# A change to a kernel

A Trainium2 kernel in raw Bass. Each change is traced through the code before it is run; then its result is given, and at the end why.

## The inputs

From the reference program:

~~~python
D_MODEL = 1024
BATCH = 1
SEQ = 256
DEPTH = 2
N_MEM = 256
HEAD_DIM = 64
ROPE_THETA = 500000.0
ROPE_FRACTION = 4
RMS_EPS = 1e-6
NEG_INF = -1e30
TINY = 1e-20
DSA_HEADS = 8
DSA_IDX_HEADS = 8
DSA_IDX_DIM = 32
DSA_TOPK = 256
DSA_QBLOCK = 128
MOBA_HEADS = 8
MOBA_BLOCK = 256
MOBA_TOPK = 3
MOBA_QBLOCK = 32
NSA_HEADS = 16
NSA_GROUPS = 4
NSA_CMP_LEN = 32
NSA_CMP_STRIDE = 16
NSA_SEL_LEN = 64
NSA_SEL_TOPK = 16
NSA_WINDOW = 512
NSA_QBLOCK = 32
NSA_FORCE = 1e4
MEM_HEADS = 4
MEM_HEAD_DIM = 128
D_FF = ((8 * D_MODEL + 3 * 256 - 1) // (3 * 256)) * 256
AB_SIZES = (DSA_HEADS * HEAD_DIM, HEAD_DIM, HEAD_DIM, DSA_IDX_HEADS * DSA_IDX_DIM, DSA_IDX_DIM, DSA_IDX_HEADS, MOBA_HEADS * HEAD_DIM, MOBA_HEADS * HEAD_DIM, MOBA_HEADS * HEAD_DIM)
AB_WIDTH = sum(AB_SIZES)
AB_MIX_WIDTH = (DSA_HEADS + MOBA_HEADS) * HEAD_DIM
C_SIZES = (NSA_HEADS * HEAD_DIM,) + (NSA_GROUPS * HEAD_DIM,) * 6 + (NSA_HEADS * 3,)
C_WIDTH = sum(C_SIZES)
C_MIX_WIDTH = NSA_HEADS * HEAD_DIM
def setup_inputs(seed=0):
    out = dict(first_inputs(seed))
    for name, value in second_inputs(seed + 1).items():
        if name != "x":
            out[name + "_2"] = value
    return out
def setup_inputs(seed=0):
    import zlib
    import numpy as np
    out = dict(_drawn_inputs(seed))
    spreads = {}
    factors = {'norm_mem': 8.0,
     'norm_mem_src': 7.384,
     'dsa_q_norm': 8.0,
     'dsa_k_norm': 8.0,
     'moba_q_norm': 8.0,
     'moba_k_norm': 8.0,
     'nsa_q_norm': 8.0,
     'nsa_kcmp_norm': 8.0,
     'nsa_ksel_norm': 8.0,
     'nsa_kwin_norm': 8.0,
     'nsa_cmp_pos_k': 7.731,
     'mem_q_norm': 8.0,
     'mem_k_norm': 8.0,
     'gm_ln_b_2': 20.39,
     'mla_q_norm_g_2': 8.0,
     'mla_kv_norm_g_2': 4.918,
     'hg_norm_g_2': 23.431,
     'ffn_norm_g_2': 3.654,
     'gm_ln_g_2': 8.0,
     'gm_b_s_2': 2.682,
     'ff_conv_b_2': 8.0}
    for name, (base, spread) in spreads.items():
        noise = np.random.default_rng([zlib.crc32(name.encode()), seed]).standard_normal(out[name].shape)
        drawn = base * np.exp(spread * noise) if base else spread * noise
        out[name] = jnp.asarray(drawn.astype(out[name].dtype))
    for name, factor in factors.items():
        out[name] = (out[name] * factor).astype(out[name].dtype)
    return out
~~~

## The kernel

This version passes the check below. Parts that the changes do not touch are left out, as marked.

~~~python
from contextlib import ExitStack
import numpy as np
import concourse.bass as bass
from concourse import mybir
F32 = mybir.dt.float32
I32 = mybir.dt.int32
ALU = mybir.AluOpType
ACT = mybir.ActivationFunctionType
AX_X = mybir.AxisListType.X
P = 128
TOK = 256
TT = TOK // P
# ... lines 13 to 26 left out
FT = FF // P
GM_INNER, GM_GROUPS = 2048, 8
# ... lines 29 to 43 left out
def make_plan():
# ... lines 45 to 54 left out
    for i in range(LAYERS2):
        if i % 3 == 0:
            plan += [Linear(f"gm_v{i}", "V", DK, 16, "act"), Linear(f"gm_u{i}", "S", DK, 16, "act"),
                     Linear(f"gm_out{i}", "S", 16, DK, "dve")]
# ... lines 59 to 70 left out
    tile = group = pairs = 0
    freed = {"dve": 0, "act": 0}
    who, used, counts = [], [], [0, 0]
    for lin in plan:
        lin.tile0, lin.g0 = tile, group
# ... lines 76 to 84 left out
        if lin.kind == "S":
# ... lines 86 to 89 left out
            elif lin.name.startswith("gm_u"):
# ... lines 91 to 102 left out
            if lin.name.startswith("gm_out"):
                lin.ktiles = [(0, 4), (4, 3), (7, 1)]
            lin.pairs, lin.at = [], {}
            lin.pair0 = counts[grows]
            at = tile
            for kind, ns in lin.units:
                for n in ns:
                    lin.at[n] = group + len(places)
                    if kind != "pair":
                        places.append([(group + len(places)) % 2])
                        direct = lin.name == "hg_f" or lin.name.startswith("gm_u") or lin.name.startswith("up") and n == 0
                        engines.append("act" if direct else "dve")
                if kind == "pair":
                    lin.pairs.append((ns, at, group + len(places)))
                    places.append(PAIRS[pairs % 2])
                    engines.append("dve")
                    pairs += 1
                at += lin.K * len(ns)
            counts[grows] += len(lin.pairs)
        lin.groups = len(places)
# ... lines 123 to 128 left out
    last, waits = {}, []
# ... lines 130 to 146 left out
PLAN, FREER, TILES, USED, BANK_WAITS = make_plan()
# ... lines 148 to 189 left out
HID, TM, QT = 0, 5632, 11008
QRT, KT, KWT, OT, PB, PT, MEMS = QT + 2048, QT + 4096, QT + 6144, QT + 7168, QT + 9216, QT + 10752, QT + 11776
ARENA = MEMS + 2 * DK * TOK
def build(nc, stream, adaw_d, crow_d, xin, memin, cols_d, rows_d, gmrows_d, gmws_d, cmpw_d, consts_d, pos_d, out_d):
    with ExitStack() as ctx:
# ... lines 195 to 202 left out
        arena = sb("arena", [P, ARENA])
# ... lines 204 to 253 left out
        downW = [[view(TM + 1024 + m * FT // 2 * P, FT // 2, P) for m in range(3)] + [view(at, FT // 2, P)]
# ... lines 255 to 260 left out
        gm_uW, gm_outW = view(QT + 6144, 2, 4, DK // 2, P), [view(QT + 6144 + DK * P * m, DK, P) for m in range(4)]
# ... lines 262 to 276 left out
        gm_u = view(HID, GM_INNER // P, TOK)
# ... lines 278 to 296 left out
        def add_units(tag, pairs, make):
            first = len(units)
            for pair in range(pairs):
# ... lines 300 to 356 left out
        U_MLA = add_units("mla", 4, mla_unit)
        def pair_jobs(c0, n, dst, d0):
            out = []
            for i in range(0, n, 2):
                m = min(2, n - i)
                out.append(dict(srcs=[tm[:, t, c0 + P * (i + j):c0 + P * (i + j + 1)] for j in range(m)
                                      for t in range(TT)], dst=dst[:, d0 + i:d0 + i + m, :]))
            return out
        turn_sets, n_turn = {}, [0]
        def add_turns(name, jobs):
            turn_sets[name] = (n_turn[0], jobs)
            n_turn[0] += len(jobs)
        dupk = view(HID + 1600, TT, 2 * HD)
        dupi = view(HID + 1856, TT, 4 * IDX_DIM)
        dupn = view(OT, TT, 8, 2 * HD)
        dupr = view(HID + 768, TT, 2 * HD)
        add_turns("idx", [dict(srcs=[tm[:, t, AB_IQ + P * j:AB_IQ + P * j + P] for j in range(2) for t in range(TT)],
                               dst=qrT[:, 0:2, :]),
                          dict(srcs=[dupi[:, t, :] for t in range(TT)], dst=qrT[:, 2:3, :])])
        add_turns("ab0", pair_jobs(AB_Q, 4, qT, 0) + [dict(srcs=[dupk[:, t, :] for t in range(TT)], dst=kT[:, 0:1, :])])
        add_turns("ab1", pair_jobs(AB_BQ, 4, qT, 4))
        add_turns("ab2", pair_jobs(AB_BK, 4, kT, 1))
        for i in range(2):
            add_turns(f"memk{i}", pair_jobs(0, 4, kT, 0))
            add_turns(f"memq{i}", pair_jobs(1024, 4, qT, 0))
            if i == 0:
                add_turns("nsa_c", pair_jobs(NS_KC, 4, qrT, 0))
                add_turns("nsa_q", pair_jobs(NS_Q, 8, qT, 0))
                add_turns("nsa_k", [dict(srcs=[dupn[:, t, g + j, :] for j in range(2) for t in range(TT)],
                                         dst=(kT if g < 4 else kwT)[:, g % 4:g % 4 + 2, :]) for g in range(0, 8, 2)])
                add_turns("nsa_qr", pair_jobs(NS_Q, 8, qrT, 0))
        add_turns("mla_q", pair_jobs(0, 2, view(HID, 3, TOK), 0))
        add_turns("mla_kv", [dict(srcs=[tm[:, t, 256:384] for t in range(TT)], dst=view(HID, 3, TOK)[:, 2:3, :])])
        add_turns("mla_kr", [dict(srcs=[dupr[:, t, :] for t in range(TT)], dst=krT.unsqueeze(1))])
        add_turns("mla_qr", pair_jobs(512, 4, qrT, 0))
        NORMS = {}
        for name in (["mix0", "mem", "mem0", "ffn0", "mix1", "mem1", "ffn1"]
                     + [f"{n}2_{i}" for i in range(LAYERS2) for n in ("mix", "ffn")] + ["final"]):
            NORMS[name] = len(NORMS)
        H_DONE, n_h = {}, 0
        for name in NORMS:
            if name != "mem":
                H_DONE[name] = n_h
                n_h += TT * DK
        SHIFTED = {}
        for i in range(LAYERS2):
            for n in ("mix", "ffn"):
                SHIFTED[f"{n}2_{i}"] = len(SHIFTED)
        WHOLE = ("mix0", "mem")
        ROOTS, SQUARES, ADDED, TAILS = {}, {}, {}, {}
        n_root = n_square = n_added = n_tail = 0
        for name in NORMS:
            ROOTS[name], SQUARES[name], ADDED[name], TAILS[name] = n_root, n_square, n_added, n_tail
            n_root += 1 if name in WHOLE else TT
            n_square += DK if name in WHOLE else DK + TAIL
            n_added += 0 if name in WHOLE else DK - TAIL - 1 + TT
            n_tail += 0 if name in WHOLE else TAIL
        SOURCE = {"mem0": "ab_out", "ffn0": "memo0", "mix1": "down0", "mem1": "nsa_out", "ffn1": "memo1",
                  "mix2_0": "down1", "final": f"cdown{LAYERS2 - 1}"}
        for i in range(LAYERS2):
            SOURCE[f"ffn2_{i}"] = (f"gm_out{i}", "mla_o", "hg_o")[i % 3]
            if i:
                SOURCE[f"mix2_{i}"] = f"cdown{i - 1}"
        HALF_FREED = {}
        for name, source in SOURCE.items():
            lin = PLAN[source]
            for n in range(TAIL):
                HALF_FREED[FREER[lin.g0 + lin.groups - TAIL + n][1]] = TAILS[name] + n + 1
        MOVING_SUMS, n_sums = {}, 0
        for lin in PLAN.values():
            if lin.kind == "V":
                MOVING_SUMS[lin.name] = n_sums
                n_sums += 1
            if lin.kind == "S" and not lin.name.startswith("gm_u") and lin.name != "hg_q":
                MOVING_SUMS[lin.name] = n_sums
                n_sums += len(lin.ktiles)
        DOWN_GROUP = [lin.g0 + p + 1 for lin in PLAN.values() if lin.kind == "S" and not lin.grows
                      for p in range(len(lin.pairs))]
        UP_PAIRS = [(t, g, lin.name) for lin in PLAN.values() if lin.kind == "S" and lin.grows
                    for _, t, g in lin.pairs]
        def up_own(q):
            name = UP_PAIRS[q][2][:2]
            return [{"gm": gm_uW, "hg": hg_W}.get(name, upW)[:, q % 2, m] for m in range(4)]
        def down_own(name):
            return gm_outW if name.startswith("gm_out") else downW[name != "down0"]
        FIRST = {}
        for g, place in enumerate(USED):
            if len(place) > 1:
                FIRST[g] = len(FIRST) + 1
        hg_first = [0] + [2 + 4 * lv for lv in range(9)]
        block = ctx.enter_context(nc.Block())
        @block.gpsimd
        def _(pool):
            def rows(n, name, at):
                o, w = ROWS[name]
                pool.dma_start(rowt[:, at:at + w], rows_d[:, o:o + w]).then_inc(sem("rows_in"), 16)
                return at + w
            def ada_tiles(first, last):
                for n in range(first, last):
                    if n >= ADA_RING:
                        pool.wait_ge(sem("ada_done"), n - ADA_RING + 1)
                    pool.dma_start(adat[:, n % ADA_RING, :], adaw_d[n]).then_inc(sem(f"ada_in{n % ADA_RING}"), 16)
            def gm_rows(j):
                pool.wait_ge(sem("gm_free"), 1 + j)
                pool.dma_start(view(QT, GMROW), gmrows_d[j]).then_inc(sem("gm_in"), 16)
                pool.dma_start(gm_ws, gmws_d[j]).then_inc(sem("gm_in"), 16)
            pool.wait_ge(sem("slab_in1"), 16)
            pool.dma_start(crow[:, :], crow_d).then_inc(sem("crow_in"), 16)
            rows(0, "ab", 0)
            pool.wait_ge(sem("rows_in"), 16)
            pool.wait_ge(sem("rows_used0"), 1)
            rows(2, "memk0", rows(1, "memq0", 0))
            pool.wait_ge(sem("rows_in"), 48)
            pool.wait_ge(sem("rows_used1"), 1)
            rows(4, "kcmp", rows(3, "nsa", 0))
            pool.wait_ge(sem("rows_in"), 80)
            ada_tiles(0, ADA_T // 2 + ADA_RING)
            pool.wait_ge(sem("hid_free"), 1)
            pool.dma_start(view(HID, 2 * CMP_LEN * HD + 2 * HD), cmpw_d).then_inc(sem("cmpw_in"), 16)
            pool.wait_ge(sem("cmpw_in"), 16)
            pool.wait_ge(sem("rows_used2"), 1)
            rows(6, "memk1", rows(5, "memq1", 0))
            pool.wait_ge(sem("rows_in"), 112)
            pool.wait_ge(sem("rows_used3"), 1)
            rows(7, "mla", 0)
            pool.wait_ge(sem("rows_in"), 128)
            gm_rows(0)
            ada_tiles(ADA_T // 2 + ADA_RING, 3 * ADA_T + ADA_RING)
            pool.wait_ge(sem("h_done"), H_DONE["mix2_2"] + TT * DK)
            nc.gpsimd.memset(view(2048 * 4, 4096), 0.0)
            nc.gpsimd.memset(hg_K2[:, :, :], 0.0)
            nc.gpsimd.memset(hg_a[:, 0:2, :, :], 0.0).then_inc(sem("hg_zero"), 1)
            pool.wait_ge(sem("freed_dve"), FREER[PLAN["hg_q"].g0 + PLAN["hg_q"].groups - 1][1])
            nc.gpsimd.memset(hg_Q2[:, :, :], 0.0).then_inc(sem("hg_zero"), 1)
            ada_tiles(3 * ADA_T + ADA_RING, 3 * ADA_T + 3 * ADA_RING)
            gm_rows(1)
            ada_tiles(3 * ADA_T + 3 * ADA_RING, LAYERS2 * ADA_T)
            pool.wait_ge(sem("gm_in"), 64)
        @block.tensor
        def _(pe):
            seen, released = [0], [0]
            def mm(out, lhsT, rhs, start, stop):
                return nc.tensor.matmul(out, lhsT, rhs, start=start, stop=stop)
            def tile(t, n=1):
                d = t // SLAB
                while seen[0] <= d:
                    pe.wait_ge(sem(f"slab_in{seen[0] % RING}"), 16 * (seen[0] // RING + 1))
                    seen[0] += 1
                at = t % (RING * SLAB) * P
                return ring[:, at:at + n * P]
            def release(ins, free, t):
                n = t // SLAB - released[0]
                if n > 0 and free:
                    ins.then_inc(sem("slab_used"), n)
                    released[0] += n
            def bank_free(g):
                for engine, n in BANK_WAITS[g].items():
                    if engine == "dve" and n in HALF_FREED:
                        pe.wait_ge(sem("x_half"), HALF_FREED[n])
                    else:
                        pe.wait_ge(sem("freed_" + engine), n)
            def linear(name, moving, ready=None, after=None, norm=None, head=0):
                lin = PLAN[name]
                t, g = lin.tile0, lin.g0
                tail = TAIL if norm is not None else 0
                def whole(n):
                    bank_free(g + n)
                    for k in range(lin.K):
# ... lines 525 to 614 left out
            def seven(name, moving, sums, ready, sums_done, norm=None, after=None):
# ... lines 616 to 634 left out
                def pair(p, t, g):
                    q = lin.pair0 + p
# ... lines 637 to 649 left out
                            pe.wait_ge(sem("up_summed"), q + 1)
                        else:
                            pe.wait_ge(sem("down_summed"), 4 * q + (m + 1 if p == 0 else 4))
# ... lines 653 to 839 left out
            def down(name, norm):
                def ready(at, k, half):
                    if name in ("down0", "down1"):
# ... lines 843 to 881 left out
            def body():
# ... lines 883 to 974 left out
                for i in range(LAYERS2):
                    hin = (lambda k: h[:, k, :])
                    if i % 3 == 0:
# ... lines 978 to 993 left out
                        seven(f"gm_u{i}", hin, upT[1], lambda at, k, half: None, MOVING_SUMS[f"gm_v{i}"] + 1,
                              None, mixes)
                        seven(f"gm_out{i}", lambda k: gm_u[:, k, :], gm_outT,
                              lambda at, k, half: pe.wait_ge(sem("gm_mixed"), GM_GROUPS * n3 + k // 2 + 1),
                              MOVING_SUMS[f"gm_out{i}"] + 3, f"ffn2_{i}")
# ... lines 999 to 1118 left out
        def _(act):
# ... lines 1120 to 1221 left out
            def conv(i):
                lin = PLAN[f"cup{i}"]
                paired = {ns[0]: g for ns, _, g in lin.pairs}
                tapped = sum(len(PLAN[f"cup{j}"].pairs) for j in range(i))
# ... lines 1226 to 1264 left out
            def body():
# ... lines 1266 to 1330 left out
                for i in range(LAYERS2):
                    if i % 3 == 0:
# ... lines 1333 to 1358 left out
                        lin = PLAN[f"gm_u{i}"]
                        deviations(0)
                        p = 0
                        for kind, ns in lin.units:
                            g = lin.at[ns[0]] if kind == "one" else lin.pairs[p][2]
                            if kind == "one":
                                act.wait_ge(sem("mm_done"), g + 1)
                                nc.scalar.activation(gm_u[:, ns[0], :], banks[USED[g][0]][:, 0:TOK], gelu
                                                     ).then_inc(sem("freed_act"), 1)
                            else:
# ... lines 1369 to 1371 left out
                                nc.scalar.activation(gm_u[:, ns[0]:ns[0] + 2, :].rearrange("p a t -> p (a t)"),
# ... lines 1373 to 1405 left out
                    else:
# ... lines 1407 to 1414 left out
                        for p, (ns, _, g) in enumerate(lin.pairs):
# ... lines 1416 to 1424 left out
                        for p, (_, _, g) in enumerate(PLAN["hg_q"].pairs):
# ... lines 1426 to 1463 left out
        def _(dve):
# ... lines 1465 to 1484 left out
            def residual(name, norm, gain, gate=None, between=None, ebuf=None, between_halves=None):
# ... lines 1486 to 1499 left out
                for p in range(len(lin.pairs) if lin.kind == "S" else 0):
                    for r in range(4):
                        if p + 1 < len(lin.pairs):
                            down_weights(name)
# ... lines 1504 to 1574 left out
                four_sums(base, DK // 2, up_own(q)).then_inc(sem("up_summed"), 1)
# ... lines 1576 to 1580 left out
            def down_weights(name):
                lin = PLAN[name]
                q, r = divmod(down_sums[0], 4)
                down_sums[0] += 1
                if q >= lin.pair0 + len(lin.pairs):
                    raise ValueError(name)
                if q:
                    dve.wait_ge(sem("down_read" if r < 3 else "mm_done"), 3 * (q - 1) + r + 1 if r < 3 else DOWN_GROUP[q - 1])
                if r >= 2:
                    dve.wait_ge(sem("down_summed"), 4 * q + r + 1 - 2 + (r == 3))
                base = lin.pairs[q - lin.pair0][1]
                weight_sum(base, lin.K // 2, down_own(name), (0, 2, 1, 3)[r]).then_inc(sem("down_summed"), 1)
# ... lines 1593 to 1701 left out
            def up_tiles(i, early=None):
# ... lines 1703 to 1735 left out
                for _ in range(4):
                    down_weights(f"down{i}")
            def conv(i):
                lin = PLAN[f"cup{i}"]
                paired = {ns[0]: g for ns, _, g in lin.pairs}
                tapped = sum(len(PLAN[f"cup{j}"].pairs) for j in range(i))
# ... lines 1742 to 1785 left out
                for _ in range(4):
                    down_weights(f"cdown{i}")
# ... lines 1788 to 1858 left out
            def body():
# ... lines 1860 to 2008 left out
                residual("down0", "mix1", col("norm_mix1", 0, DK), None, ada_tiles((2, 1, 1, 2, 1, 1, 2, 2, 1)), low)
# ... lines 2010 to 2087 left out
                for i in range(LAYERS2):
                    gate, gain = fin[:, 0, 0:DK], fin[:, 1, DK:2 * DK]
                    modulation(i, 1)
                    if i % 3 == 0:
                        n3 = i // 3
                        lin = PLAN[f"gm_v{i}"]
                        units_done = len(lin.panels) * n3
                        def panel_weights(u):
                            four_sums(lin.panels[u][0], DK, [panelW[u % 2][:, m] for m in range(4)]
                                      ).then_inc(sem("panel_summed"), 1)
                        def panel_out(u, g):
                            dve.wait_ge(sem("first_copied"), FIRST[g])
                            dve.wait_ge(sem("panel_mid"), units_done + u + 1)
                            dve.wait_ge(sem("gm_gelu"), 2 * (units_done + u))
                            second = pair56[:, :, :].rearrange("p b (s q) -> p (b s) q", q=TOK)[:, 1:3, :]
                            middle, last = (banks[b].rearrange("p (s q) -> p s q", q=TOK) for b in (7, 3))
                            link(V.tensor_tensor(wide[:, 0:5:4, :], second, wide[:, 7:8, :].broadcast_to([P, 2, TOK]),
                                                 ALU.add))
                            link(V.tensor_tensor(wide[:, 5:7, :], middle, wide[:, 4:5, :].broadcast_to([P, 2, TOK]),
                                                 ALU.add))
                            V.tensor_tensor(wide[:, 3, :], middle[:, 0, :], wide[:, 6, :], ALU.add
                                            ).then_inc(sem("panel_read"), 1)
                            dve.wait_ge(sem("mm_done"), g + 1)
                            V.tensor_tensor(wide[:, 1:3, :], last, wide[:, 5:7, :], ALU.add
                                            ).then_inc(sem("freed_dve"), 1)
                        dve.wait_ge(sem("h_done"), H_DONE[f"mix2_{i}"] + TT * DK)
                        moving_sums(h, upT[1], 0, DK // 2)
                        panel_weights(0)
                        dve.wait_ge(sem("gm_in"), 32 * (1 + n3))
                        link(V.tensor_tensor(gm_ws, gm_ws, const("tri").unsqueeze(1).broadcast_to(
                            [P, GM_GROUPS, P]), ALU.mult))
                        panel_weights(1)
                        for u, (_, g) in enumerate(lin.panels):
                            panel_out(u, g)
                            if u == 0:
                                panel_weights(2)
                        dve.wait_ge(sem("freed_act"), FREER[lin.g0 + TT - 1][1])
                        dve.wait_ge(sem("gm_gelu"), 2 * (units_done + len(lin.panels)))
                        total, mean, var, inv = (stat[:, 4, TT * j:TT * j + TT] for j in range(4))
                        link(V.tensor_reduce(total, stat[:, 3, 0:8].rearrange("p (t q) -> p t q", t=TT), AX_X, ALU.add))
                        V.tensor_scalar(mean, total, -1.0 / GM_INNER, None, ALU.mult).then_inc(sem("gm_mean"), 1)
                        up_weights()
                        up_weights()
                        dve.wait_ge(sem("gm_sq"), 4 * (1 + n3))
                        V.tensor_reduce(var, stat[:, 3, 8:12].rearrange("p (t q) -> p t q", t=TT), AX_X, ALU.add
                                        ).then_inc(sem("gm_var"), 1)
                        dve.wait_ge(sem("gm_root"), 1 + n3)
                        link(V.reciprocal(inv, var))
                        for t in range(TT):
                            link(V.scalar_tensor_tensor(gm_v[:, t, :], gm_v[:, t, :], mean[:, t:t + 1], gm_lng,
                                                        ALU.add, ALU.mult))
                            ins = V.scalar_tensor_tensor(gm_v[:, t, :], gm_v[:, t, :], inv[:, t:t + 1], gm_lnb,
                                                         ALU.mult, ALU.add)
                        ins.then_inc(sem("gm_v_normed"), 1)
                        lin = PLAN[f"gm_u{i}"]
                        def mixed(m):
                            j = GM_GROUPS * n3 + m
                            dve.wait_ge(sem("gm_mix"), j + 1)
                            if m >= 2:
                                dve.wait_ge(sem("gm_mixed"), j - 1)
                            s = banks[GM_MB[m % 2]][:, :].rearrange("p (a t) -> p a t", t=P)
                            V.tensor_tensor(gm_t2[:, m % 2], s, gm_bs[:, m, :].unsqueeze(1).broadcast_to(
                                [P, 2 * TT, P]), ALU.add).then_inc(sem("gm_mix_read"), 1)
                        def gated(m):
                            j = GM_GROUPS * n3 + m
                            dve.wait_ge(sem("gm_mix_read"), j + 1)
                            if 2 * m in GM_PAIRED:
                                dve.wait_ge(sem("gm_gated"), len(lin.pairs) * n3 + GM_PAIRED.index(2 * m) + 1)
                            else:
                                dve.wait_ge(sem("freed_act"), FREER[lin.at[2 * m + 1]][1])
                            u = gm_u[:, 2 * m:2 * m + 2, :].rearrange("p f (c t) -> p (f c) t", c=TT)
                            V.tensor_tensor(u, u, gm_t2[:, m % 2], ALU.mult).then_inc(sem("gm_mixed"), 1)
                        def mixed_sums(b):
                            j, w = PLAN[f"gm_out{i}"].ktiles[b]
                            dve.wait_ge(sem("gm_mixed"), GM_GROUPS * n3 + j + w)
                            moving_sums(gm_u, gm_outT, j, w)
                        for p, (_, _, g) in enumerate(lin.pairs):
                            if p >= 2:
                                dve.wait_ge(sem("gm_gated"), len(lin.pairs) * n3 + p - 1)
                            combined(g, high[:, p % 2]).then_inc(sem("freed_dve"), 1)
                            for m in ((0,), (1,), (2, 3), (4, 5), (6,))[p]:
                                mixed(m)
# ... lines 2170 to 2183 stand in the diff
                        sums = stat[:, 1, 0:2 * TT]
                        sq = view(HID + 1024, TT, 384)
                        dve.wait_ge(sem("rows_in"), 16 * 8)
                        for w, (name, a, b) in enumerate((("mla_q", 0, MLA_QR), ("mla_kv", MLA_QR, 384))):
                            lin = PLAN[name]
                            for t in range(TT):
                                dve.wait_ge(sem("mm_done"), lin.g0 + t + 1)
                                V.tensor_copy(tm[:, t, a:a + 256], banks[(lin.g0 + t) % 2][:, 0:256]
                                              ).then_inc(sem("freed_dve"), 1)
                                dve.wait_ge(sem("freed_dve"), FREER[lin.g0 + t][1])
                                s = sums[:, 2 * w + t:2 * w + t + 1]
                                link(V.tensor_tensor(sq[:, t, a:b], tm[:, t, a:b], tm[:, t, a:b], ALU.mult))
                                link(V.tensor_reduce(s, sq[:, t, a:b], AX_X, ALU.add))
                                V.tensor_scalar(s, s, 1.0 / (b - a), None, ALU.mult).then_inc(sem("mla_sums"), 1)
                                if w and t == 0:
                                    rotate_at(0, tm[:, 0, 384:448], 1, MLA_ROPE, MLA_ROPE, 12, view(PB, 1024))
                                dve.wait_ge(sem("mla_root"), 2 * w + t + 1)
                                link(V.reciprocal(s, s))
                                ins = V.scalar_tensor_tensor(tm[:, t, a:b], tm[:, t, a:b], s, rowt[:, a:b],
                                                             ALU.mult, ALU.mult)
                            ins.then_inc(sem(name + "_normed"), 1)
                        rotate_at(1, tm[:, 1, 384:448], 1, MLA_ROPE, MLA_ROPE, 12, view(PB, 1024))
                        for t in range(TT):
                            ins = V.tensor_copy(dupr[:, t, :].rearrange("p (a d) -> p a d", a=2),
                                                tm[:, t, 384:448].unsqueeze(1).broadcast_to([P, 2, MLA_ROPE]))
                        ins.then_inc(sem("mla_kr"), 1)
                        evacuate("mla_qr", lambda t, c, w: tm[:, t, 512 + c:512 + c + w])
                        dve.wait_ge(sem("freed_dve"), FREER[PLAN["mla_qr"].g0 + 1][1])
                        rotate(tm[:, :, 512:1024], MLA_HEADS, MLA_ROPE, MLA_ROPE, 12, view(PB, 1024))
                        V.engine_nop().then_inc(sem("mla_rope"), 1)
                        evacuate("mla_va", lambda t, c, w: tm[:, t, 1024 + c:1024 + c + w])
                        attention(*U_MLA)
                        residual("mla_o", f"ffn2_{i}", gain, gate)
                    else:
                        dve.wait_ge(sem("h_done"), H_DONE[f"mix2_{i}"] + TT * DK)
                        moving_sums(h, hg_T, 0, DK // 2)
                        up_weights()
                        up_weights()
                        lb = col("lb", 0, LAYERS2 * DK).rearrange("p (l k) -> p l k", l=LAYERS2)
                        m, s, lo, up = (hg_lb[:, j, :] for j in range(4))
                        link(V.tensor_reduce(m, lb.rearrange("p l k -> p k l"), AX_X, ALU.max))
                        V.tensor_tensor(lb, lb, m.unsqueeze(1).broadcast_to([P, LAYERS2, DK]), ALU.subtract
                                        ).then_inc(sem("lb_max"), 1)
                        dve.wait_ge(sem("lb_exp"), 1)
                        link(V.tensor_reduce(s, lb.rearrange("p l k -> p k l"), AX_X, ALU.add))
                        link(V.reciprocal(s, s))
                        link(V.tensor_reduce(lo, lb[:, 1:i + 1, :].rearrange("p l k -> p k l"), AX_X, ALU.add))
                        link(V.tensor_tensor(lo, lo, s, ALU.mult))
                        link(V.tensor_scalar(up, lo, -1.0, 1.0, ALU.mult, ALU.add))
                        link(V.memset(ones_row, 1.0))
                        lin = PLAN["hg_f"]
                        def forget(t):
                            V.tensor_scalar(hg_b[:, t, :], hg_b[:, t, :], up[:, t:t + 1], lo[:, t:t + 1],
                                            ALU.mult, ALU.add).then_inc(sem("hg_forget"), 1)
                            dve.wait_ge(sem("hg_forget"), t + 1)
                            V.tensor_scalar(hg_k[:, t, :], hg_b[:, t, :], -1.0, 1.0, ALU.mult, ALU.add)
                        def forget_pair(p):
                            dve.wait_ge(sem("hg_sig"), p + 1)
                            forget(2 * p + 2)
                            forget(2 * p + 3)
                        for t in range(2):
                            dve.wait_ge(sem("freed_act"), FREER[lin.at[t]][1])
                            forget(t)
                        for p, (_, _, g) in enumerate(lin.pairs):
                            combined(g, hg_E[:, p % 2]).then_inc(sem("freed_dve"), 1)
                            if p >= 1:
                                forget_pair(p - 1)
                            up_weights()
                        forget_pair(2)
                        for p, (ns, _, g) in enumerate(PLAN["hg_q"].pairs):
                            e = hg_E[:, (p + 1) % 2]
                            link(combined(g, e))
                            V.tensor_copy(hg_q[:, ns[0]:ns[0] + 2, :].rearrange("p a t -> p (a t)"),
                                          e[:, 0:4, :].rearrange("p s q -> p (s q)")).then_inc(sem("freed_dve"), 1)
                            if p < 2:
                                up_weights()
                        for t in range(8):
                            dve.wait_ge(sem("hg_log"), t + 1)
                            ins = V.tensor_tensor_scan(hg_b[:, t, :], ones_row, hg_e[:, t, :], 0.0,
                                                       ALU.mult, ALU.add)
# ... lines 2264 to 2379 left out
        lin = PLAN[name]
# ... lines 2381 to 2412 left out
def kernel(**inputs):
# ... lines 2414 to 2426 left out
    for i in range(LAYERS2):
        parts[f"cup{i}"], parts[f"cdown{i}"] = a["ff_w_up_2"][i], a["ff_w_down_2"][i]
        if i % 3 == 0:
            w = a["gm_w_in_2"][i // 3]
            parts[f"gm_u{i}"], parts[f"gm_v{i}"], parts[f"gm_out{i}"] = w[:, :2048], w[:, 2048:], a["gm_w_out_2"][i // 3]
# ... lines 2432 to 2486 left out
~~~

## The check

Each version is built for the chip and then run in the instruction-level simulator with its race detector on. The run must end, and the outputs must be finite and agree with the reference within bounds. A version can fail by a data race, a semaphore race, a deadlock, NaN or inf, wrong values, a read of memory that it has not written, or a refusal by the build. The simulator fills memory that was never written with NaN and refuses most reads of bytes that still belong to an earlier tile.

## Change 1, to the kernel above

~~~diff
--- before.py
+++ after.py
@@ -2170,14 +2170,14 @@
                                 gated(m)
                             if p + 2 < len(lin.pairs):
                                 up_weights()
+                            if p == 3:
+                                for r in range(3):
+                                    down_weights(f"gm_out{i}")
                         mixed_sums(0)
-                        down_weights(f"gm_out{i}")
-                        down_weights(f"gm_out{i}")
+                        mixed_sums(1)
                         mixed(7)
-                        mixed_sums(1)
                         gated(7)
                         mixed_sums(2)
-                        down_weights(f"gm_out{i}")
                         down_weights(f"gm_out{i}")
                         residual(f"gm_out{i}", f"ffn2_{i}", gain, gate, None, high)
                     elif i % 3 == 1:
~~~

### Trace

1. Hunks, in order.
 - Added inside the pair loop at `p == 3`: three calls of `down_weights(f"gm_out{i}")` (r = 0, 1, 2). They write `gm_outW`, read `gm_out` weight tiles and increment `down_summed`.
 - Removed after `mixed_sums(0)`: two `down_weights` calls. `mixed_sums(1)` takes their place, now ahead of `mixed(7)`; it reads `gm_u` and writes `gm_outT`.
 - Removed: the old `mixed_sums(1)` after `mixed(7)`, and one of the last two `down_weights`. One (r = 3) stays.

2. Count of calls. Before: 2 + 1 + 1 = 4. After: 3 + 1 = 4. `divmod(down_sums[0], 4)` still gives r = 0, 1, 2, 3 for the first pair of `gm_out`, so `residual` finds the counter where it was. The count is consistent.

3. Loop trips. The tuple `((0,), (1,), (2, 3), (4, 5), (6,))[p]` serves five pairs, p = 0 to 4. `if p + 2 < len(lin.pairs): up_weights()` runs at p = 0, 1, 2, so the sums for pair 4 are made at p = 2. At p = 3 the vector queue has met `combined(g, ...)` for pair 3 only; `combined` for pair 4 comes in the next trip.

4. Does `mixed_sums(1)` still find its inputs? `ktiles` is `[(0, 4), (4, 3), (7, 1)]`, so b = 1 waits for `gm_mixed` at 8·n3 + 7, chunks 0 to 6. The old order called it before `gated(7)`, and `mixed(7)` does not increment `gm_mixed`, so `gated(6)` already lay in the loop. The wait is met by earlier instructions of the same queue, with no cycle. `mixed(7)` then waits for `gm_mixed` at 8·n3 + 6, also met. The move drops the earlier `gm_mix` wait for chunk 7 in front of this write to `gm_outT`; the placement of `gm_outT` is left out, so nothing is claimed there.

5. Where do the new early writes land? `gm_uW = view(QT + 6144, 2, 4, DK // 2, P)`. With `DK` = 1024/128 = 8, one set is 4·4·128 = 2048 elements per partition:
 - set 0: QT+6144 to QT+8192
 - set 1: QT+8192 to QT+10240

 `gm_outW` is `view(QT + 6144 + DK * P * m, DK, P)`, 1024 elements each. Entries 0 and 1 cover all of set 0; entries 2 and 3 cover all of set 1. The two names share the same bytes.

6. Which entries are written at p = 3? `(0, 2, 1, 3)[r]` selects sums 0, 2, 1 for r = 0, 1, 2. The body of `weight_sum` is left out; with `down_own(name)` as its destination list, the selected entries are 0, 2 and 1. Entry 0 lies in set 0 and entry 2 in set 1. Pair 4 uses set `q % 2` with q = `lin.pair0 + 4`. Either parity meets one of these writes, so the unseen value of `pair0` does not matter.

7. Does a wait in `down_weights` cover the tensor engine's reads of pair 4? For r < 3 it waits `down_read` at 3·(q − 1) + r + 1, where q counts pairs of the down kind: that concerns the previous down pair, long finished. For r = 2 it adds `down_summed` at 4q + 1, a same-engine order among the sums. Neither mentions `mm_done` of pair 4.

8. Could something else order it? Formerly, `combined` of p = 4 came first and consumed pair 4's products. Now that lies behind the new writes. `mixed(4)` and `mixed(5)` wait for `gm_mix`, whose tensor-side place sits in omitted `mixes` lines; the per-pair list fits mixes issued after pair 3, ahead of pair 4. `up_summed` orders only the earlier write before the reads, not these overwrites after them. The Trainium skill's architecture page says engines run in parallel and meet only through semaphores, so queue order on the vector engine holds nothing back on the tensor engine.

9. Is an early slab wait a danger? `weight_sum` now needs `gm_out` tiles sooner. Ring size and tile positions are omitted, so no cycle can be shown.

10. Weighing: the vector engine overwrites `gm_uW` bytes of pair 4 while the tensor engine may still have to read them, with no printed wait between. Wrong products could follow, but the unordered access is met first. The forecast is a data race on the arena at QT+6144 to QT+10240; the one reservation is the omitted order of the mixes.

Verdict before the run: it fails with a data race (chance of passing: 7 in 100).

### Result

The version failed with a data race.

~~~text
RaceCondition: Single-core race (core 0)
WRITE(arena) without proper synchronization with prior op READ(arena) which is PE instruction #3569, but this WRITE is only synchronized with PE instructions through #3556.
Prior Instruction I-5132 :  PE Matmult wait:S[up_summed]>=47 out=[dt.float32@pair56_set+512:[[1024, 128], [1, 128]]] in=[dt.float32@arena_set+22784:[[26880, 128], [1, 128]], dt.float32@arena_set+17152:[[26880, 128], [1, 128]]] start_tensor_calc=True stop_tensor_calc=False tile_size=(128, 128) tile_position=(0, 0) 
Current Instruction I-16945 : DVE TensorTensor wait:S[slab_in3]>=384 out=[dt.float32@arena_set+17152:[[26880, 128], [1, 1024]]] in=[dt.float32@ring_set+2048:[[11264, 128], [1, 1024]], dt.float32@ring_set+3072:[[11264, 128], [1, 1024]]] op=AluOpType.add  update:S[down_summed]++1
~~~

## Trying a fix

Steps 5 to 8 found it: `arena_set+17152` is QT + 6144, entry 0 of `gm_outW`. The Matmult's `up_summed` >= 47 gives q = 46, set 0, likely pair 4. The writes must follow `combined` of pair 4, so their trip becomes p = 4.

~~~diff
--- before.py
+++ after.py
@@ -2171,5 +2171,5 @@
                             if p + 2 < len(lin.pairs):
                                 up_weights()
-                            if p == 3:
+                            if p == 4:
                                 for r in range(3):
                                     down_weights(f"gm_out{i}")
~~~

At p = 4 the three sums follow `combined` of the last pair, as the first two did in the passing version, and still precede `mixed_sums(0)`. The call count stays four. The third sum now comes sooner, and `mixed_sums(1)` still writes `gm_outT` ahead of the `gm_mix` wait of `mixed(7)`. If `gm_outT` shares bytes with inputs of mix 7, a second race appears. That unseen placement is the main doubt. Chance of passing: 77 in 100.

The patched version passed the check.

The run confirms that the three sums are free of the race once they stand in the last trip, and that `mixed_sums(1)` ahead of `mixed(7)` brings no second race in the simulator; the patched version was not run on a chip. The patch cures the fault. It gives up the overlap of these sums with pair 4's matmuls. That `combined` supplies the wait rests on its left-out body.

## Why change 1 failed

The deciding rule comes from the code: an entry of `gm_outW` may be written only after the matmuls that read the same bytes as `gm_uW` have been waited for. No printed wait in `down_weights` covers those reads. Before the change its calls stood after the loop, behind `combined` of the last `gm_u` pair, which likely waits for that pair's products.

A chip is exposed too: the Trainium skill calls unsynchronised access by independent engines a real hazard. Corruption there was not run.

The trace in hindsight. Steps 5 to 8 decided it.

Step 6 leaned on the omitted `weight_sum` body; the message's output bears out entry 0. Step 8's placing of the mixes was a guess, and the result settles the reservation in step 10: the mixes as issued do not cover the read. Step 9's slab doubt did not show before the race, nor in the patched version, which makes its three calls ahead of `mixed_sums(0)`. The order of `mixed_sums(1)`, left open in step 4, passed there as well.

To carry over. When writes move ahead of a wait that covered another engine's reads, compare the addresses of all named views over the same memory, and check that each early write is still ordered after the reads of the bytes it overwrites.
